# A change to a kernel

A Trainium2 kernel in raw Bass. Each change is traced through the code before it is run; then its result is given, and at the end why.

## The inputs

From the reference program:

~~~python
D_MODEL = 1024
BATCH = 1
SEQ = 256
DEPTH = 1
CHUNK = 64
PLE_DIM = 256
BRANCH_WIDTH = D_MODEL // 2
N_BRANCH = 4
SG_BLOCK = 128
SG_GROUPS = 4
SG_WIDTH = BRANCH_WIDTH
GLA_HEADS = 4
GLA_DK = 64
GLA_DV = BRANCH_WIDTH // GLA_HEADS
GLA_RANK = 16
GLA_TAU = 16.0
ATT_HEADS = 8
ATT_HD = BRANCH_WIDTH // ATT_HEADS
ATT_BAND = 9
MAX_REL = 256
REL_TABLE = CHUNK + MAX_REL
CONV_WIDTH = BRANCH_WIDTH
CONV_K = 31
D_FF = 4 * D_MODEL
EPS = 1e-6
NEG_INF = -1e30
IN_SPLITS = (SG_WIDTH, SG_WIDTH,
             GLA_HEADS * GLA_DK, GLA_HEADS * GLA_DK, GLA_HEADS * GLA_DV, GLA_HEADS * GLA_DV, GLA_RANK,
             ATT_HEADS * ATT_HD, ATT_HEADS * ATT_HD, ATT_HEADS * ATT_HD,
             CONV_WIDTH, CONV_WIDTH)
IN_COLS = 2 * SG_WIDTH + 2 * GLA_HEADS * GLA_DK + 2 * GLA_HEADS * GLA_DV + GLA_RANK + 3 * ATT_HEADS * ATT_HD + 2 * CONV_WIDTH
M_HEADS = 4
M_HEAD_DIM = 128
M_WIDTH = M_HEADS * M_HEAD_DIM
M_CONV = 4
M_CHUNK = 64
A_HEADS = 8
A_HEAD_DIM = 64
N_MOD = 6
def setup_inputs(seed=0):
    out = dict(first_inputs(seed))
    for name, value in second_inputs(seed + 1).items():
        if name != "x":
            out[name + "_2"] = value
    return out
def setup_inputs(seed=0):
    import zlib
    import numpy as np
    out = dict(_drawn_inputs(seed))
    spreads = {}
    factors = {'sg_ln_g': 4.262,
     'sg_ln_b': 8.0,
     'gla_b_a': 4.42,
     'gla_norm_g': 3.788,
     'conv_dw_b': 4.11,
     'conv_ln_g': 3.356,
     'conv_ln_b': 8.0,
     'b_gate': 8.0,
     'norm3_g': 8.0,
     'b_ple_gate': 8.0,
     'ada_b_2': 2.75,
     'norm1_g_2': 8.0,
     'norm2_g_2': 8.0,
     'normf_g_2': 26.611,
     'conv_b_2': 175.21,
     'm_norm_g_2': 31.552}
    for name, (base, spread) in spreads.items():
        noise = np.random.default_rng([zlib.crc32(name.encode()), seed]).standard_normal(out[name].shape)
        drawn = base * np.exp(spread * noise) if base else spread * noise
        out[name] = jnp.asarray(drawn.astype(out[name].dtype))
    for name, factor in factors.items():
        out[name] = (out[name] * factor).astype(out[name].dtype)
    return out
~~~

## The kernel

This version passes the check below. Parts that the changes do not touch are left out, as marked.

~~~python
from contextlib import ExitStack
import numpy as np
import concourse.bass as bass
from concourse import mybir
F32 = mybir.dt.float32
F32R = mybir.dt.float32r
I32 = mybir.dt.int32
ALU = mybir.AluOpType
ACT = mybir.ActivationFunctionType
AXX = mybir.AxisListType.X
D = 1024
T = 256
KD = 8
# ... lines 14 to 16 left out
EPS = 1e-6
# ... lines 18 to 88 left out
    off, at = {}, 0
# ... lines 90 to 119 left out
def slab_ends():
    out, u = {}, 0
    for name, (kind, w, lead, c0, m, K) in zip(NAMES, plan()):
# ... lines 123 to 127 left out
        else:
            u += m // 128 * K
# ... lines 130 to 135 stand in the diff
    "sg": ([14, 14], [8, 11, 12, 15, 16, 22, 24, 25, 26], [9, 23, 24]),
    "gla": ([19, 25, 28, 30, 32, 32, 34, 39], [20, 22, 24, 27, 29, 31, 36, 38, 41, 43],
            [20, 21, 22, 25, 33, 34, 37, 39, 42]),
    "att": ([n for h in range(4) for n in (44 + 6 * h, 48 + 6 * h, 50 + 6 * h)],
            [n for h in range(4) for n in (45 + 6 * h, 47 + 6 * h, 51 + 6 * h)],
# ... lines 141 to 151 stand in the diff
    "rope": [186, 188, 190, 192],
    "att2": [n for h in range(4) for n in (196 + 5 * h, 197 + 5 * h, 199 + 5 * h)] + [215],
# ... lines 154 to 159 left out
    def up(self, *name, by=1):
        self.n += by
        for each in (name if isinstance(name[0], tuple) else (name,)):
            self.value[each] = self.n
        return self.h, by
    def at(self, *name):
        return self.h, self.value[name] if self.fixed else 0
# ... lines 167 to 171 left out
    def wait_ge(self, h, value):
        if self.seen.get(h.name, 0) < value:
            self.seen[h.name] = value
            self.engine.wait_ge(h, value)
# ... lines 176 to 180 left out
def build(nc, A, out):
    ctx = ExitStack()
    COFF, NCOL = columns()
    PLAN = dict(zip(NAMES, plan()))
# ... lines 185 to 187 left out
    for name, after in STEPS.items():
        for of, each in zip(steps, after if isinstance(after, tuple) else (after,) * 3):
# ... lines 190 to 195 stand in the diff
        every = []
        def signals(names):
            of = [Signal(ctx.enter_context(nc.semaphore(name))) for name in names.split()]
            every.extend(of)
            return of
# ... lines 201 to 203 left out
        cols = sb("cols", [128, NCOL])
        mats = sb("mats", [128, NMAT])
        ones = sb("ones", [128, 128])
        cosT = sb("cosT", [128, T])
        sinT = sb("sinT", [128, T])
        H = sb("H", [128, KD, T])
        Ahi = sb("Ahi", [128, KD, T], F32R)
        Alo = sb("Alo", [128, KD, T], F32R)
        mod = sb("mod", [128, 48])
        modg = sb("modg", [128, 24])
        shb = sb("shb", [128, 8])
        t512 = [sb(f"t512_{i}", [128, 512]) for i in range(2)]
        nrm = sb("nrm", [128, 5 * T])
        acc, aw, std = nrm[:, 0:T], nrm[:, T:2 * T], nrm[:, 2 * T:3 * T]
        rbc, rbc2 = nrm[:, 3 * T:4 * T], nrm[:, 4 * T:5 * T]
        hv = [t512[i][:, j * T:(j + 1) * T] for i in range(2) for j in range(2)]
        banks = [ctx.enter_context(nc.psum_tensor(f"bank{i}", [128, 512], F32)) for i in range(8)]
        p1 = ExitStack()
        s1 = lambda name, shape, dt=F32: sb(name, shape, dt, p1)
        TB = s1("TB", [128, 8, 384])
        bc1 = s1("bc1", [128, 1792])
        sgw = s1("sgw", [128, 4, 128])
        wa2 = s1("wa2", [16, 256])
        gates = s1("gates", [128, 8, T])
        merged = s1("merged", [128, 8, T])
        u_t = merged[:, 0:4, :]
# ... lines 230 to 235 stand in the diff
        gq = s1("gq", [128, 2, T])
        gr = s1("gr", [128, 4, T])
        aT = nrm[:, 0:T]
        la = s1("la", [128, 2, 256])
        lb = s1("lb", [128, 2, 256])
        aq = s1("aq", [128, 4, T])
        ak = s1("ak", [128, 4, T])
        av = s1("av", [128, 2, 512])
# ... lines 244 to 250 stand in the diff
        P1 = s1("P1", [128, 2, 384])
        stat2 = s1("stat2", [128, 16])
        p1.close()
        p2 = ExitStack()
# ... lines 255 to 271 stand in the diff
        s3 = lambda name, shape, dt=F32: sb(name, shape, dt, p3)
# ... lines 273 to 279 left out
        ifg = s3("ifg", [128, T])
# ... lines 281 to 311 left out
        ident = mat("I")
        pairv = lambda b: b[:, :].rearrange("p (j t) -> p j t", j=2)
        flat = lambda t, p: t[:, 2 * p:2 * p + 2, :].rearrange("p a t -> p (a t)")
        half = lambda j: slice(j * T, (j + 1) * T)
# ... lines 316 to 320 left out
        x_in = signals("x0 x1 x2 x3")
        ar_in = signals("ar0 ar1 ar2")
        g1_in, cols_in, mats_in, bc1_in, sgw_in, wa2_in, tb_in, pos_in, pT_in, bc2_in, stored = signals(
            "g1 cols_l mats_l bc1_l sgw_l wa2_l tb_l pos_l pT_l bc2_l stored")
        hi, lo_v, mm, drained_s, drained_v = signals("hi lo_v mm drained_s drained_v")
        sq, added, summed, root, rstd = signals("sq added summed root rstd")
        ones_v, pad_g, sgm_g, tbm_g, mpad_g = signals("ones_v pad_g sgm_g tbm_g mpad_g")
        xh_s, xh_v = signals("xh_s xh_v")
        xa_m, xa_s, xa_v = signals("xa_m xa_s xa_v")
        xb_m, xb_s, xb_v = signals("xb_m xb_s xb_v")
# ... lines 331 to 334 left out
        emb_s, emb_v, emb_m = signals("emb_s emb_v emb_m")
        conv_v, conv_s, conv_pe = signals("conv_v conv_s conv_pe")
        sg_v, sg_s, sg_pe = signals("sg_v sg_s sg_pe")
        gla_v, gla_s, gla_pe = signals("gla_v gla_s gla_pe")
        att_v, att_s, att_pe = signals("att_v att_s att_pe")
# ... lines 340 to 346 stand in the diff
        ml_v, ml_s, ml_pe, rope_v, rope_pe = signals("ml_v ml_s ml_pe rope_v rope_pe")
        mo_s, gab_s, merge2_v, merge2_s = signals("mo_s gab_s merge2_v merge2_s")
        zg_v, zg_s, fg_s, out_v = signals("zg_v zg_s fg_s out_v")
# ... lines 350 to 356 left out
        def sync_program(sp):
            w = Waiting(sp)
            def load_slab(s):
                if s >= NRAW:
                    w.wait_ge(*hi.at(s - NRAW))
                    w.wait_ge(*low(s - NRAW))
                sp.dma_start(raw[:, s % NRAW, :], A["stream"][s]).then_inc(*raw_in[s % NRAW].up(s, by=16))
            def fetch(n):
# ... lines 365 to 371 stand in the diff
                fetch(1)
                for n in range(48):
                    fetch(n + 2)
                    yield
            tasks = {"ada": ada()}
            def load_x(p):
                sp.dma_start(H[:, 2 * p:2 * p + 2, :], A["xT"][:, 2 * p:2 * p + 2, :]).then_inc(*x_in[p].up("in", by=16))
            load_x(0)
# ... lines 380 to 385 stand in the diff
            load_slab(2)
            sp.dma_start(cols[:, 8:NCOL], A["cols"][:, 8:NCOL]).then_inc(*cols_in.up("in", by=16))
            load_slab(3)
            load_slab(4)
            sp.dma_start(mats[:, :], A["mats"]).then_inc(*mats_in.up("in", by=16))
            for s in range(5, 7):
                load_slab(s)
            for name in NAMES:
                if name == "gq":
                    sp.dma_start(TB[:, :, :], A["TB"]).then_inc(*tb_in.up("in", by=16))
                if name == "ff1":
                    w.wait_ge(*mm.at("wo", 3))
                    sp.dma_start(posi, A["pos"]).then_inc(*pos_in.up("in", by=16))
# ... lines 399 to 405 stand in the diff
                        continue
# ... lines 407 to 413 stand in the diff
                        sp.dma_start(bc1[:, :], A["bc1"]).then_inc(*bc1_in.up("in", by=16))
                        sp.dma_start(sgw[:, :, :], A["sgw"]).then_inc(*sgw_in.up("in", by=16))
                        sp.dma_start(wa2[:, :], A["wa2"]).then_inc(*wa2_in.up("in", by=16))
            for p in range(4):
                w.wait_ge(*out_v.at(p))
                sp.dma_start(out[:, 2 * p:2 * p + 2, :], H[:, 2 * p:2 * p + 2, :]).then_inc(*stored.up(p, by=16))
            w.wait_ge(*stored.at(3))
        def tensor_program(pe):
            w = Waiting(pe)
            def total(tag, b):
                w.wait_ge(*ones_v.at("set"))
                w.wait_ge(*added.at(tag, 3))
                pe.matmul(banks[b][:, 0:T], ones[:, :], acc, start=True, stop=True).then_inc(*summed.up(tag))
            def r1():
                w.wait_ge(*ones_v.at("set"))
                w.wait_ge(*added.at("r1", 3))
                for tt in range(2):
                    for j in range(2):
                        i = pe.matmul(banks[5][:, tt:tt + 1], t512[0][:, j * T + tt * 128:j * T + tt * 128 + 128],
                                      ones[:, 0:1], start=j == 0, stop=j == 1)
                i.then_inc(*summed.up("r1c"))
                for j in range(2):
                    i = pe.matmul(banks[3][:, 0:T], ones[:, :], t512[0][:, half(j)], start=j == 0, stop=j == 1)
                i.then_inc(*summed.up("r1"))
                yield
            def conv():
                w.wait_ge(*att_v.at("lo", 3))
                for ct in range(4):
                    w.wait_ge(*conv_v.at("tap", 30, ct))
                    i = pe.matmul(banks[3][:, 0:T], ones[:, :], cv[:, ct, :], start=ct == 0, stop=ct == 3)
                i.then_inc(*conv_pe.up("mean"))
                yield
                w.wait_ge(*conv_s.at("sq"))
                for ct in range(4):
                    i = pe.matmul(banks[3][:, 0:T], ones[:, :], ypad[:, ct, 0:T], start=ct == 0, stop=ct == 3)
                i.then_inc(*conv_pe.up("var"))
# ... lines 450 to 515 left out
            def att():
                for hp in range(4):
# ... lines 518 to 531 left out
                    for hf in range(2):
                        b, sp = banks[6 + hf], pbuf[hf][0]
# ... lines 534 to 541 left out
                    if hp:
                        w.wait_ge(*att_v.at("lo", hp - 1))
                    for hf in range(2):
                        h, pt = 2 * hp + hf, pbuf[hf][1]
                        o = banks[3][64 * hf:64 * hf + 64, 0:T]
                        w.wait_ge(*att_s.at("p", hp, hf))
                        pe.matmul(o, av[:, 0, h * 64:(h + 1) * 64], pt[:, 0:256], start=True, stop=False,
                                  skip_group_check=True)
# ... lines 550 to 571 stand in the diff
                for tt in range(2):
                    i = pe.transpose(banks[3][:, tt * 128:tt * 128 + 128], ifg[:, tt * 128:(tt + 1) * 128], ident)
                i.then_inc(*ifg_pe.up("t"))
                for _ in range(4):
# ... lines 576 to 581 left out
            def mlstm():
# ... lines 583 to 626 left out
            def rope():
                for p in range(4):
                    b = banks[5 + p % 2]
                    w.wait_ge(*drained("aqk", p))
                    if p >= 2:
                        w.wait_ge(*rope_v.at("m", p - 2))
                    for j in range(2):
                        i = pe.matmul(b[:, j * T:(j + 1) * T], mat("RT"), a8[:, 2 * p + j, :], start=True, stop=True)
                    i.then_inc(*rope_pe.up(p))
                    yield
            def att2():
                for hp in range(4):
# ... lines 639 to 652 left out
                    for hf in range(2):
                        b, sp = banks[5 + hf], pbuf2[hf][0]
# ... lines 655 to 662 left out
                    else:
                        w.wait_ge(*root.at("A"))
                    for hf in range(2):
# ... lines 666 to 668 left out
                        pe.matmul(o, av2[:, 0, h * 64:(h + 1) * 64], pt[:, 0:256], start=True, stop=False,
# ... lines 670 to 677 stand in the diff
                    w.wait_ge(*xh_v.at(k))
                    return Yhi[1 + k // 4][:, k % 4, :], Ylo[1 + k // 4][:, k % 4, :]
                if name == "br0":
                    w.wait_ge(*sg_s.at("hi", k // 2))
                    w.wait_ge(*sg_v.at("lo", k // 2))
                    return Yhi[0][:, k, :], Ylo[0][:, k, :]
                if name == "br1":
                    w.wait_ge(*gla_s.at("hi", k))
# ... lines 686 to 798 left out
            for name in NAMES[1:]:
                kind, _, _, _, m, K = PLAN[name]
                if kind == "T":
                    bs = [bank(name, tt) for tt in range(2)]
                    for k in range(K):
                        xh, xl = ready(name, k)
                        wh, wl = weights(m // 128)
                        for tt in range(2):
# ... lines 807 to 811 left out
                            if of:
                                i.then_inc(*mm.up(*of))
# ... lines 814 to 817 left out
                for p in range(-(-m // 2)):
                    nt = min(2, m - 2 * p)
                    b = bank(name, p)
# ... lines 821 to 827 stand in the diff
                        os = [b[:, half(j)] for j in range(2)]
                    for k in range(K):
                        xh, xl = ready(name, k)
                        for j in range(nt):
# ... lines 832 to 839 left out
                            if of:
                                i.then_inc(*mm.up(*of))
                            if u % SLAB == 0 and not last:
# ... lines 843 to 850 stand in the diff
                if name == "ple":
                    total("r3", 3)
                if name == "dn":
                    total("r5", 3)
        def vector_program(v):
# ... lines 856 to 866 left out
            def add_squares(tag, p, t):
                w.wait_ge(*sq.at(tag, p))
                if p:
                    w.wait_ge(*added.at(tag, p - 1))
                    v.tensor_tensor(acc, acc, t[:, 0:T], ALU.add).then_inc(*added.up(tag, p, 0))
                    w.wait_ge(*added.at(tag, p, 0))
                    v.tensor_tensor(acc, acc, t[:, T:2 * T], ALU.add).then_inc(*added.up((tag, p)))
                else:
                    v.tensor_tensor(acc, t[:, 0:T], t[:, T:2 * T], ALU.add).then_inc(*added.up((tag, p)))
            def reciprocal(tag, dst):
                w.wait_ge(*root.at(tag))
                v.reciprocal(dst, std).then_inc(*rstd.up(tag))
# ... lines 879 to 907 left out
            def r1():
                w.wait_ge(*root.at("r1c"))
                v.reciprocal(stat[:, 10:12], stat[:, 8:10]).then_inc(*rstd.up("r1c"))
                reciprocal("r1", rbc)
                yield
            def xa():
                w.wait_ge(*rstd.at("r1"))
                yield from split_x(lambda k: col("n1g", k), rbc, xa_m, xa_s, xa_v,
                                   lambda k: Ahi[:, k, :], lambda k: Alo[:, k, :])
# ... lines 917 to 925 left out
                            v.tensor_scalar(o, y, c, col("cb", ct), ALU.mult, ALU.add).then_inc(*conv_v.up("tap", j, ct))
# ... lines 927 to 973 left out
                        v.tensor_tensor(ov, bv, bias, ALU.add).then_inc(*sg_v.up("add", gp, n))
# ... lines 975 to 1069 left out
            def att():
                w.wait_ge(*tbm_g.at("set"))
                for hp in range(4):
                    scores(hp, 4, pbuf, stat2, lambda h: TB[:, h, :], att_v, att_s, att_pe)
                    yield
                    weigh(hp, pbuf, stat2, att_v, att_s)
                    yield
                    w.wait_ge(*att_s.at("hi", hp))
                    v.tensor_tensor(Ylo[1][:, hp, :], banks[3][:, 0:T], Yhi[1][:, hp, :].bitcast(F32), ALU.subtract
                                    ).then_inc(*att_v.up("lo", hp))
                    yield
            def att2():
                for hp in range(4):
                    scores(hp, 5, pbuf2, stat3, lambda h: mat("CM", 384), att2_v, att2_s, att2_pe)
                    yield
                    weigh(hp, pbuf2, stat3, att2_v, att2_s)
                    yield
                    yield
                    w.wait_ge(*att2_s.at("hi", hp))
                    v.tensor_tensor(Yalo[:, hp, :], t512[1 - hp % 2][:, 0:T], Yahi[:, hp, :].bitcast(F32),
                                    ALU.subtract).then_inc(*att2_v.up("lo", hp))
            def trig():
# ... lines 1092 to 1099 left out
                for dst, shift in ((sinT, 0.0), (cosT, hp)):
# ... lines 1101 to 1117 left out
                    w.wait_ge(*trig_v.at("top", shift))
                    v.tensor_scalar(o, o, -3.1415925, None, ALU.max).then_inc(*trig_v.up("angle", shift))
# ... lines 1120 to 1143 stand in the diff
                for i, (sc, gn) in enumerate(((8, "m1g"), (32, "m2g"))):
                    o = modg[:, 8 * i:8 * i + 8]
# ... lines 1146 to 1157 stand in the diff
            def x4():
# ... lines 1159 to 1167 stand in the diff
                                           op0=ALU.mult, op1=ALU.mult).then_inc(*res_v.up("fin", k))
                    if k % 2:
                        yield
            def mconv():
                w.wait_ge(*mpad_g.at("set"))
# ... lines 1173 to 1296 left out
            def rope():
                for p in range(4):
# ... lines 1299 to 1312 left out
                    if p < 2:
# ... lines 1314 to 1321 stand in the diff
                                              in1=hi_[:, k, 0:T].bitcast(F32), op0=ALU.mult, op1=ALU.subtract)
            def gain(tag, p, of):
                w.wait_ge(*(drained_v if tag == "wo" else res_v).at(tag, p))
# ... lines 1325 to 1327 left out
            def ahead(tag, p, g, hi_, lo_):
                w.wait_ge(*(drained_v if tag == "wo2" else res_v).at(tag, p))
                for k in (2 * p, 2 * p + 1):
                    w.wait_ge(*ah_s.at(tag, k))
                    scaled_low(k, g(k), hi_, lo_).then_inc(*ah_v.up((tag, k)))
            def shift(tag, src, hi_, lo_):
                for c in (T, T + 1):
                    w.wait_ge(*shift_s.at(tag, c))
# ... lines 1336 to 1355 stand in the diff
                if name == "br0":
# ... lines 1357 to 1407 left out
            def after_pair(name, p, b):
# ... lines 1409 to 1431 left out
                elif name == "ff2":
# ... lines 1433 to 1441 left out
                    add_squares("r3", p, t512[0])
                elif name == "pg":
                    t = araw[:, p % 3, 0:512]
                    w.wait_ge(*mm.at(name, p))
                    w.wait_ge(*rstd.at("r3"))
# ... lines 1447 to 1460 stand in the diff
                elif name == "mv":
                    w.wait_ge(*mm.at(name, p))
                    w.wait_ge(*bc2_in.at("in"))
                    v.tensor_tensor(mv[:, p, :], b[:, :], bc2[:, :], ALU.add).then_inc(*drained_v.up((name, p)))
                elif name == "pa":
                    w.wait_ge(*mm.at(name, p))
# ... lines 1467 to 1501 left out
            def after(name):
                if name == "ff1":
                    w.wait_ge(*emb_s.at("hi"))
# ... lines 1505 to 1520 stand in the diff
                    fin_b(1)
                if name == "pm":
                    shift("wo2", mod[:, 24:32], hi0, lo0)
# ... lines 1524 to 1552 left out
            v.tensor_tensor(t512[0][:, :], t512[0][:, :], t512[1][:, :], ALU.add).then_inc(*added.up("r1", 1))
            w.wait_ge(*sq.at("r1", 3))
            v.tensor_tensor(scr[:, 0:512], scr[:, 0:512], scr[:, 512:1024], ALU.add).then_inc(*added.up("r1", 2))
            w.wait_ge(*added.at("r1", 2))
            v.tensor_tensor(t512[0][:, :], t512[0][:, :], scr[:, 0:512], ALU.add).then_inc(*added.up("r1", 3))
# ... lines 1558 to 1570 left out
        def scalar_program(a):
# ... lines 1572 to 1581 left out
            def square(tag, p, t):
                a.activation(t, H[:, 2 * p:2 * p + 2, :], ACT.Square).then_inc(*sq.up((tag, p)))
# ... lines 1584 to 1612 left out
            def xa():
                yield from split_x(xa_m, xa_s, lambda k: Ahi[:, k, :])
# ... lines 1615 to 1690 left out
            def att():
                for hp in range(4):
                    exps(hp, pbuf, stat2, att_v, att_s)
                    yield
                    turned(hp, 6, pbuf, att_s, att_pe)
                    yield
                    w.wait_ge(*att_pe.at("o", hp, 1))
                    a.activation(Yhi[1][:, hp, :], banks[3][:, 0:T], ACT.Copy).then_inc(*att_s.up("hi", hp))
                    yield
            def att2():
                for hp in range(4):
# ... lines 1702 to 1707 left out
                    if hp >= 2:
                        w.wait_ge(*att2_v.at("lo", hp - 2))
                    w.wait_ge(*att2_pe.at("o", hp, 1))
                    a.activation(t, banks[7][:, 0:T], ACT.Identity, bias=col("bav", hp)).then_inc(*att2_s.up("o", hp))
                    w.wait_ge(*att2_s.at("o", hp))
# ... lines 1713 to 1736 stand in the diff
            def mconv():
                for p in range(4):
                    yield
                    yield
                    w.wait_ge(*mqk_v.at(p, 3, 1))
                    m = mqk[:, 2 * p:2 * p + 2, :]
                    a.activation(m, m, ACT.Silu).then_inc(*mqk_s.up(p))
                    yield
            def ifg_task():
                w.wait_ge(*ifg_v.at("ift"))
                a.activation(lf[:, :, :], ift[:, :, 4:8], ACT.Abs).then_inc(*ifg_s.up("abs"))
                yield
                w.wait_ge(*ifg_s.at("abs"))
                a.activation(lf[:, :, :], lf[:, :, :], ACT.Exp, scale=-1.0).then_inc(*ifg_s.up("exp"))
                yield
                w.wait_ge(*ifg_s.at("exp"))
                a.activation(lf[:, :, :], lf[:, :, :], ACT.Ln, bias=1.0).then_inc(*ifg_s.up("ln"))
                yield
            def mlstm():
                for hp in range(2):
# ... lines 1757 to 1775 left out
                    for i in range(2):
                        w.wait_ge(*ml_pe.at("n", hp, i))
                        a.activation(hsc[:, i, 0, :], banks[3 + i][:, 0:T], ACT.Sqrt, scale=1.0 / 128, bias=col("eps")
                                     ).then_inc(*ml_s.up("root", hp, i))
                    yield
                    for i in range(2):
                        h = 2 * hp + i
                        w.wait_ge(*ml_v.at("y", h))
# ... lines 1784 to 1790 stand in the diff
                for k in (2 * p, 2 * p + 1):
                    a.activation(Ahi[:, k, :], H[:, k, :], ACT.Copy, scale=col(of, k)).then_inc(*ga_s.up((tag, k)))
            def ahead(tag, p, g, hi_):
                w.wait_ge(*(drained_v if tag == "wo2" else res_v).at(tag, p))
                w.wait_ge(*mod_v.at("gg"))
                for k in (2 * p, 2 * p + 1):
                    a.activation(hi_[:, k, 0:T], H[:, k, :], ACT.Copy, scale=g(k)).then_inc(*ah_s.up((tag, k)))
# ... lines 1798 to 1813 left out
            def after_pair(name, p, b):
# ... lines 1815 to 1863 left out
                elif name == "ple":
                    w.wait_ge(*emb_v.at("lo"))
                    copied(name, p, b[:, :], ple[:, pair, :], ACT.Copy)
                elif name == "pg":
                    t = araw[:, p % 3, 0:512]
                    w.wait_ge(*drained_v.at(name, p))
                    for j in range(2):
# ... lines 1871 to 1879 stand in the diff
                    a.activation(std, banks[6][:, 0:T], ACT.Sqrt, scale=1.0 / D, bias=col("eps2")
                                 ).then_inc(*aw_s.up("root"))
                elif name == "mq1":
                    w.wait_ge(*mm.at(name, p))
# ... lines 1884 to 1926 left out
            def after(name):
# ... lines 1928 to 1959 left out
                if name == "zu0":
# ... lines 1961 to 1967 left out
                    a.activation(flat(Uhi, 0), sg_[:, 0, :], ACT.Copy).then_inc(*xu_s.up(0))
                if name == "dn":
                    square_root("r5", 3)
            def first_high(k):
                w.wait_ge(*x_in[k // 2].at("in"))
# ... lines 1973 to 1979 stand in the diff
                c = slice(q * 512, q * 512 + 512)
                w.wait_ge(*first_in[q].at("in"))
                a.activation(whi[:, 0, c], raw[:, 0, c], ACT.Copy).then_inc(*hi.up(("half", q), (q - 1,)))
# ... lines 1983 to 2001 left out
        def gpsimd_program(g):
            w = Waiting(g)
            g.memset(ypad[:, :, 0:30], 0.0).then_inc(*pad_g.up("set"))
            w.wait_ge(*pad_g.at("set"))
            w.wait_ge(*sgw_in.at("in"))
            g.memset(sgw[64:128, :, 0:64], 0.0).then_inc(*sgm_g.up("set"))
            w.wait_ge(*sgm_g.at("set"))
            w.wait_ge(*tb_in.at("in"))
            g.memset(TB[0:64, :, 64:128], NEG).then_inc(*tbm_g.up("first"))
            w.wait_ge(*tbm_g.at("first"))
# ... lines 2012 to 2018 stand in the diff
        for program, _ in programs:
# ... lines 2020 to 2081 left out
    half = 32
# ... lines 2083 to 2127 left out
    A = {n: nc.dram_tensor("in_" + n, a.shape, mybir.dt.from_np(a.dtype), kind="ExternalInput").ap()
         for n, a in arrays.items()}
# ... lines 2130 to 2134 left out
~~~

## The check

Each version is built for the chip and then run in the instruction-level simulator with its race detector on. The run must end, and the outputs must be finite and agree with the reference within bounds. A version can fail by a data race, a semaphore race, a deadlock, NaN or inf, wrong values, a read of memory that it has not written, or a refusal by the build. The simulator fills memory that was never written with NaN and refuses most reads of bytes that still belong to an earlier tile.

## Change 1, to the kernel above

~~~diff
--- before.py
+++ after.py
@@ -130,6 +130,8 @@
             if u % SLAB == 0:
                 out[name, 0] = out[name, 1] = u // SLAB - 1
     return out
+ADA = [66, 68, 70, 72, 74, 77, 79, 81] + [97 + i * 13 // 10 for i in range(40)]
+SUMS = [ADA[8 * b + 7] + 1 for b in range(6)]
 STEPS = {
     "r1": ([3], [4], [3, 5]),
     "xa": ([], [5, 6, 7, 8, 9], [5, 6, 7, 8]),
@@ -141,11 +143,13 @@
             [n for h in range(4) for n in (45 + 6 * h, 48 + 6 * h, 50 + 6 * h)]),
     "conv": ([73, 77], [*(n for n in range(18, 72) if n not in (36, 41, 63, 64)), 75, 79, 80, 81, 82, 83],
              [73, 75, 77, 79, 80, 81, 82]),
-    "trig": [98, 100, 102, 104, 106, 108],
-    "ada": [97 + b + b // 4 for b in range(48)] + [157, 158, 159, 160, 160.5, 161, 161.5],
-    "r2": [98, 99, 100],
+    "trig": ([], [98, 100, 102, 104, 106, 108], [104, 110]),
+    "ada": ([], ADA, [58]),
+    "sums": (SUMS, [n + 1 for n in SUMS] + [SUMS[5] + 3], []),
+    "r2": ([98], [100, 101], [98]),
     "xb": [172, 173, 174, 174],
-    "final": [179, 182, 185, 188, 191],
+    "A": ([181], [177, 178, 180, 184], [175, 178, 179, 182]),
+    "final": ([], [185, 187, 189, 191], []),
     "mconv": [*range(175, 187)],
     "ifg": [181, 182, 183, 184, 186],
     "mlstm": [186, 187, 189, 192, 193, 194, 200, 201, 202, 204, 207, 208, 209, 209],
@@ -190,6 +194,9 @@
             for n in each:
                 of.setdefault(n, []).append(name)
     pe_steps, v_steps, s_steps = steps
+    sp_steps = {}
+    for n in ADA:
+        sp_steps.setdefault(n, []).append("ada")
     with ctx:
         def sb(name, shape, dt=F32, c=ctx):
             return c.enter_context(nc.sbuf_tensor(name, shape, dt))
@@ -230,6 +237,7 @@
         vt = merged[:, 4:8, :].rearrange("p (a b) t -> p a (b t)", a=2)
         Yhi = [s1(f"Yhi{i}", [128, 4, T], F32R) for i in range(3)]
         Ylo = [s1(f"Ylo{i}", [128, 4, T], F32R) for i in range(3)]
+        St = s1("St", [128, 4, 2, 128])
         Zhi, Zlo = (Yhi[1], Yhi[2]), (Ylo[1], Ylo[2])
         gk = s1("gk", [128, 2, 256])
         gv = s1("gv", [128, 2, 512])
@@ -244,7 +252,6 @@
         ypad = s1("ypad", [128, 4, 30 + T])
         cv = s1("cv", [128, 4, T])
         cg = s1("cg", [128, 4, T])
-        St = s1("St", [128, 4, 2, 128])
         dec = s1("dec", [128, 2, 4])
         stat = s1("stat", [128, 16])
         scr = s1("scr", [128, 1024])
@@ -255,17 +262,19 @@
         s2 = lambda name, shape, dt=F32: sb(name, shape, dt, p2)
         Fhi = s2("Fhi", [128, 32, T], F32R)
         Flo = s2("Flo", [128, 32, T], F32R)
-        aacc = s2("aacc", [128, 6 * D])
+        Bhi = s2("Bhi", [128, 2, T], F32R)
         araw = s2("araw", [128, 3, 1024])
-        csil = s2("csil", [128, 8])
-        Bhi = s2("Bhi", [128, 2, T], F32R)
+        aacc0 = s2("aacc0", [128, 1024])
+        aacc1 = s2("aacc1", [128, 1024])
         Blo = s2("Blo", [128, 2, T], F32R)
         ple = s2("ple", [128, 8, T])
         ftmp = s2("ftmp", [128, 512])
         p2.close()
         posi, ki = ple[:, 0, :].bitcast(I32), ple[:, 1, :].bitcast(I32)
         ang, kf, pT = ple[:, 2, :], ple[:, 3, :], ple[:, 4:6, :]
-        g2 = modg[:, 16:24]
+        g2, csil = modg[:, 16:24], shb
+        aacc = (aacc0, aacc1)
+        aw2 = nrm[:, 0:2 * T]
         xb_ = Fhi[:, :, :].rearrange("p a t -> p (a t)")[:, 0:16 * (T + 2)].rearrange("p (h k t) -> p h k t", h=2, k=8)
         hib, lob = xb_[:, 0], xb_[:, 1]
         p3 = ExitStack()
@@ -340,7 +349,7 @@
         att2_v, att2_s, att2_pe = signals("att2_v att2_s att2_pe")
         gate_s, merge_v, merge_s = signals("gate_s merge_v merge_s")
         res_v, trig_v, trig_s = signals("res_v trig_v trig_s")
-        ada_v, ada_s, ada_pe, mod_v = signals("ada_v ada_s ada_pe mod_v")
+        ada_v, ada_s, ada_pe, red_v, mod_v, mod_s = signals("ada_v ada_s ada_pe red_v mod_v mod_s")
         r2_v, aw_v, aw_pe, aw_s, rb_v = signals("r2_v aw_v aw_pe aw_s rb_v")
         shift_s, shift_v, mqk_v, mqk_s = signals("shift_s shift_v mqk_v mqk_s")
         fin_v, fin_s, ifg_v, ifg_s, ifg_pe = signals("fin_v fin_s ifg_v ifg_s ifg_pe")
@@ -365,7 +374,11 @@
                 if n < 48:
                     if n >= 3:
                         w.wait_ge(*ada_v.at(n - 3))
-                    sp.dma_start(araw[:, n % 3, :], A["ada"][n // 6, :, (n % 6) * 1024:(n % 6) * 1024 + 1024]
+                    else:
+                        w.wait_ge(*gla_s.at("hi", 3))
+                        w.wait_ge(*gla_v.at("lo", 3))
+                        w.wait_ge(*gla_pe.at("o", 1))
+                    sp.dma_start(araw[:, n % 3, :], A["ada"][n % 8, :, (n // 8) * 1024:(n // 8) * 1024 + 1024]
                                  ).then_inc(*ar_in[n % 3].up(n, by=16))
             def ada():
                 fetch(0)
@@ -380,6 +393,8 @@
             for q in range(2):
                 c = slice(q * 512, q * 512 + 512)
                 sp.dma_start(raw[:, 0, c], A["stream"][0][:, c]).then_inc(*first_in[q].up("in", by=16))
+                if q == 0:
+                    load_x(1)
             load_slab(1)
             load_x(2)
             load_x(3)
@@ -399,7 +414,7 @@
                     sp.dma_start(pT, A["pT"]).then_inc(*pT_in.up("in", by=16))
                 if name == "mq0":
                     w.wait_ge(*mm.at("pg", 3))
-                    w.wait_ge(*added.at("A", 3))
+                    w.wait_ge(*aw_v.at(3))
                     sp.dma_start(bc2[:, :], A["bc2"]).then_inc(*bc2_in.up("in", by=16))
                 for what, n in EVENTS[name]:
                     if what == "pair":
@@ -407,7 +422,7 @@
                     for s in ((7, 8) if n == 1 else (n + 7,)):
                         if n >= 1 and n == int(n) and s < NS:
                             load_slab(int(s))
-                    for task in v_steps.get(n, ()):
+                    for task in sp_steps.get(n, ()):
                         if task in tasks:
                             next(tasks[task], None)
                     if n == 7:
@@ -550,22 +565,27 @@
                         pe.matmul(o[:, 128:256], av[:, 1, h * 64:(h + 1) * 64], pt[:, 256:384], start=False,
                                   stop=True, skip_group_check=True).then_inc(*att_pe.up("o", hp, hf))
                     yield
-            def ada():
-                for _ in range(48):
-                    yield
-                for g in range(12):
-                    b = banks[4 + g % 4]
-                    w.wait_ge(*ada_v.at(42 + g // 2))
-                    if g >= 4:
-                        w.wait_ge(*ada_v.at("red", g - 4))
-                    for j in range(4):
-                        c = (4 * g + j) * 128
-                        i = pe.transpose(b[:, j * 128:(j + 1) * 128], aacc[:, c:c + 128], ident)
-                    i.then_inc(*ada_pe.up(g))
-                    if g % 2:
-                        yield
+            def sums():
+                for cb in range(6):
+                    w.wait_ge(*mats_in.at("in"))
+                    w.wait_ge(*ada_v.at(8 * cb + 7))
+                    if cb:
+                        w.wait_ge(*red_v.at(cb - 1))
+                    else:
+                        w.wait_ge(*att_s.at("p", 3, 1))
+                    for j in range(8):
+                        i = pe.transpose(banks[6 + j // 4][:, j % 4 * 128:j % 4 * 128 + 128],
+                                         aacc[cb % 2][:, j * 128:j * 128 + 128], ident)
+                    i.then_inc(*ada_pe.up(cb))
+                    yield
             def r2():
                 total("r2", 3)
+                yield
+            def normed():
+                w.wait_ge(*added.at("A", 3))
+                for j in range(2):
+                    i = pe.matmul(banks[7][:, 0:T], ones[:, :], t512[0][:, half(j)], start=j == 0, stop=j == 1)
+                i.then_inc(*summed.up("A"))
                 yield
             def ifg_task():
                 w.wait_ge(*drained("mif", 0))
@@ -670,8 +690,8 @@
                                   skip_group_check=True)
                         pe.matmul(o[:, 128:256], av2[:, 1, h * 64:(h + 1) * 64], pt[:, 256:384], start=False,
                                   stop=True, skip_group_check=True).then_inc(*att2_pe.up("o", hp, hf))
-            tasks = {"r1": r1(), "conv": conv(), "sg": sg(), "gla": gla(), "att": att(), "ada": ada(), "r2": r2(),
-                     "ifg": ifg_task(), "mlstm": mlstm(), "rope": rope(), "att2": att2()}
+            tasks = {"r1": r1(), "conv": conv(), "sg": sg(), "gla": gla(), "att": att(), "sums": sums(), "r2": r2(),
+                     "A": normed(), "ifg": ifg_task(), "mlstm": mlstm(), "rope": rope(), "att2": att2()}
             def ready(name, k):
                 if name in UNNORMED:
                     w.wait_ge(*xh_s.at(k))
@@ -821,7 +841,7 @@
                     if wide:
                         second = 5 if (name, p) in (("mq0", 1), ("zu0", 0)) else 4
                         os = [b[:, 0:T + 2], banks[second][:, 0:T + 2]]
-                        w.wait_ge(*(ada_v.at("red", 11) if name == "mq0" else ml_s.at("root", 1, 1)))
+                        w.wait_ge(*(red_v.at(5) if name == "mq0" else ml_s.at("root", 1, 1)))
                         if name == "zu0":
                             w.wait_ge(*att2_s.at("p", 3, 0))
                     else:
@@ -843,8 +863,9 @@
                                 tick()
                     if (name, p) == ("mq0", 0):
                         w.wait_ge(*aw_v.at(3))
-                        pe.matmul(banks[6][:, 0:T], ones[:, :], aw, start=True, stop=True).then_inc(*aw_pe.up("aw"))
-                        total("A", 7)
+                        for j in range(2):
+                            i = pe.matmul(banks[6][:, 0:T], ones[:, :], aw2[:, half(j)], start=j == 0, stop=j == 1)
+                        i.then_inc(*aw_pe.up("aw"))
                     if (name, p) == ("zg0", 0):
                         total("r4", 3)
                     tick()
@@ -1120,24 +1141,30 @@
                     yield
             def ada():
                 w.wait_ge(*ada_s.at("c"))
-                for n in range(48):
-                    k, cb, i = n // 6, n % 6, n % 3
-                    o = aacc[:, cb * 1024:(cb + 1) * 1024]
-                    w.wait_ge(*ar_in[i].at(n))
-                    if k == 0:
-                        v.tensor_scalar(o, araw[:, i, :], csil[:, k:k + 1], None, ALU.mult).then_inc(*ada_v.up(n))
-                    else:
-                        w.wait_ge(*ada_v.at(n - 6))
-                        v.scalar_tensor_tensor(out=o, in0=araw[:, i, :], scalar=csil[:, k:k + 1], in1=o,
-                                               op0=ALU.mult, op1=ALU.add).then_inc(*ada_v.up(n))
-                    yield
-                for g in range(12):
-                    w.wait_ge(*ada_pe.at(g))
-                    v.tensor_reduce(mod[:, 4 * g:4 * g + 4], banks[4 + g % 4][:, :].rearrange("p (a c) -> p a c", a=4),
-                                    AXX, ALU.add).then_inc(*ada_v.up("red", g))
-                    if g % 2:
+                for cb in range(6):
+                    for k in range(8):
+                        n, o = 8 * cb + k, aacc[cb % 2][:, :]
+                        w.wait_ge(*ar_in[n % 3].at(n))
+                        if k == 0:
+                            if cb >= 2:
+                                w.wait_ge(*ada_pe.at(cb - 2))
+                            elif cb:
+                                w.wait_ge(*mm.at("wo", 3))
+                            v.tensor_scalar(o, araw[:, n % 3, :], csil[:, k:k + 1], None, ALU.mult).then_inc(*ada_v.up(n))
+                        else:
+                            w.wait_ge(*ada_v.at(n - 1))
+                            v.scalar_tensor_tensor(out=o, in0=araw[:, n % 3, :], scalar=csil[:, k:k + 1], in1=o,
+                                                   op0=ALU.mult, op1=ALU.add).then_inc(*ada_v.up(n))
                         yield
-                w.wait_ge(*ada_v.at("red", 11))
+            def sums():
+                for cb in range(6):
+                    w.wait_ge(*ada_pe.at(cb))
+                    for j in range(2):
+                        i = v.tensor_reduce(mod[:, 8 * cb + 4 * j:8 * cb + 4 * j + 4],
+                                            banks[6 + j][:, :].rearrange("p (a c) -> p a c", a=4), AXX, ALU.add)
+                    i.then_inc(*red_v.up(cb))
+                    yield
+                w.wait_ge(*red_v.at(5))
                 v.tensor_tensor(mod[:, :], mod[:, :], cols[:, COFF["adab"]:COFF["adab"] + 48], ALU.add
                                 ).then_inc(*mod_v.up("mod"))
                 w.wait_ge(*mod_v.at("mod"))
@@ -1146,12 +1173,20 @@
                     v.tensor_scalar(o, mod[:, sc:sc + 8], 1.0, None, ALU.add).then_inc(*mod_v.up("one", i))
                     w.wait_ge(*mod_v.at("one", i))
                     v.tensor_tensor(o, o, cols[:, COFF[gn]:COFF[gn] + 8], ALU.mult).then_inc(*mod_v.up("gain", i))
+                fg = cols[:, COFF["fg"]:COFF["fg"] + 8]
+                w.wait_ge(*mod_v.at("gain", 0))
+                v.tensor_tensor(modg[:, 0:8], modg[:, 0:8], fg, ALU.mult).then_inc(*mod_v.up("gg"))
+                yield
             def r2():
-                yield
+                fg = cols[:, COFF["fg"]:COFF["fg"] + 8]
+                v.tensor_tensor(g2, fg, fg, ALU.mult).then_inc(*mod_v.up("fg2"))
+                w.wait_ge(*mod_v.at("fg2"))
+                v.tensor_scalar(g2, g2, EPS, None, ALU.add).then_inc(*mod_v.up("g2"))
                 reciprocal("r2", rbc)
                 yield
                 w.wait_ge(*rstd.at("r2"))
                 v.tensor_tensor(rbc2, rbc, rbc, ALU.mult).then_inc(*r2_v.up("sq"))
+                yield
             def xb():
                 w.wait_ge(*rb_v.at("rb"))
                 yield from split_shifted(lambda k: modg[:, k:k + 1], lambda k: mod[:, k:k + 1], rbc2, xb_m, xb_s, xb_v)
@@ -1159,9 +1194,18 @@
                 w.wait_ge(*rstd.at("r4"))
                 yield from split_shifted(lambda k: modg[:, 8 + k:9 + k], lambda k: mod[:, 24 + k:25 + k], rbc,
                                          x4_m, x4_s, x4_v)
+            def normed():
+                w.wait_ge(*sq.at("A", 1))
+                v.tensor_tensor(t512[0][:, :], t512[0][:, :], t512[1][:, :], ALU.add).then_inc(*added.up("A", 1))
+                yield
+                for p in (2, 3):
+                    w.wait_ge(*added.at("A", p - 1))
+                    w.wait_ge(*sq.at("A", p))
+                    v.tensor_tensor(t512[0][:, :], t512[0][:, :], t512[1][:, :], ALU.add).then_inc(*added.up("A", p))
+                    yield
+                reciprocal("A", rbc)
+                yield
             def final():
-                reciprocal("A", rbc)
-                yield
                 w.wait_ge(*rstd.at("A"))
                 for k in range(8):
                     v.scalar_tensor_tensor(out=H[:, k, :], in0=H[:, k, :], scalar=col("fg", k), in1=rbc,
@@ -1314,8 +1358,8 @@
                         w.wait_ge(*rope_v.at("sum", p))
                         v.tensor_scalar(a, a, 0.125, None, ALU.mult).then_inc(*rope_v.up("done", p))
                     yield
-            tasks = {"r1": r1(), "xa": xa(), "conv": conv(), "sg": sg(), "gla": gla(), "att": att(), "trig": trig(), "ada": ada(),
-                     "r2": r2(), "xb": xb(), "final": final(), "mconv": mconv(), "ifg": ifg_task(), "mlstm": mlstm(),
+            tasks = {"r1": r1(), "xa": xa(), "conv": conv(), "sg": sg(), "gla": gla(), "att": att(), "trig": trig(), "ada": ada(), "sums": sums(),
+                     "r2": r2(), "xb": xb(), "A": normed(), "final": final(), "mconv": mconv(), "ifg": ifg_task(), "mlstm": mlstm(),
                      "rope": rope(), "att2": att2(), "x4": x4()}
             def scaled_low(k, g, hi_, lo_, tile=None):
                 return v.scalar_tensor_tensor(out=lo_[:, k, 0:T], in0=H[:, k if tile is None else tile, :], scalar=g,
@@ -1336,20 +1380,14 @@
                     v.tensor_tensor(lo_[:, :, c], src, hi_[:, :, c].bitcast(F32), ALU.subtract
                                     ).then_inc(*shift_v.up(tag, c))
             def weighted(p):
-                t = araw[:, p % 2, 512:1024]
-                w.wait_ge(*sq.at("A", p))
-                for j in range(2):
-                    k = 2 * p + j
-                    if k:
-                        w.wait_ge(*aw_v.at("k", k - 1))
-                        i = v.scalar_tensor_tensor(out=aw, in0=t[:, half(j)], scalar=g2[:, k:k + 1], in1=aw,
-                                                   op0=ALU.mult, op1=ALU.add)
+                if p:
+                    w.wait_ge(*sq.at("aw", p))
+                    if p > 1:
+                        w.wait_ge(*aw_v.at(p - 1))
                     else:
-                        w.wait_ge(*mod_v.at("g2"))
                         w.wait_ge(*summed.at("r3"))
-                        i = v.tensor_scalar(aw, t[:, half(j)], g2[:, k:k + 1], None, ALU.mult)
-                    i.then_inc(*aw_v.up(("k", k), (p,)))
-                add_squares("A", p, t)
+                    v.tensor_tensor(aw2, araw[:, 0, 512:1024] if p == 1 else aw2, araw[:, p % 2, 512:1024], ALU.add
+                                    ).then_inc(*aw_v.up(p))
             def gate_pair(name, p, b):
                 g, mg = gates[:, 2 * p:2 * p + 2, :], merged[:, 2 * p:2 * p + 2, :]
                 w.wait_ge(*gate_s.at(name[2], p // 2))
@@ -1447,14 +1485,17 @@
                     for j in range(2):
                         i = v.tensor_tensor(t[:, half(j)], b[:, half(j)], rbc, ALU.mult)
                     i.then_inc(*drained_v.up((name, p)))
+                    if p:
+                        ahead("pg", p - 1, lambda k: modg[:, k:k + 1], hib, lob)
+                        weighted(p - 1)
                     w.wait_ge(*emb_s.at("pg", p))
                     v.tensor_tensor(ple[:, pair, :], ple[:, pair, :], t.rearrange("p (j t) -> p j t", j=2), ALU.mult
                                     ).then_inc(*emb_m.up(p))
                     w.wait_ge(*emb_m.at(p))
                     v.tensor_tensor(H[:, pair, :], H[:, pair, :], ple[:, pair, :], ALU.add).then_inc(*res_v.up(name, p))
-                    ahead("pg", p, lambda k: modg[:, k:k + 1], hib, lob)
-                    if p:
-                        weighted(p - 1)
+                    if p == 3:
+                        ahead("pg", p, lambda k: modg[:, k:k + 1], hib, lob)
+                        weighted(p)
                 elif (name, p) == ("mq0", 0):
                     w.wait_ge(*aw_s.at("root"))
                     v.reciprocal(rbc2, std).then_inc(*rb_v.up("rb"))
@@ -1505,16 +1546,7 @@
                     v.tensor_tensor(Blo[:, :, :], pT, Bhi[:, :, :].bitcast(F32), ALU.subtract).then_inc(*emb_v.up("lo"))
                 if name == "ple":
                     reciprocal("r3", rbc)
-                    fg = cols[:, COFF["fg"]:COFF["fg"] + 8]
-                    v.tensor_tensor(g2, fg, fg, ALU.mult).then_inc(*mod_v.up("fg2"))
-                    w.wait_ge(*mod_v.at("fg2"))
-                    v.tensor_scalar(g2, g2, EPS, None, ALU.add).then_inc(*mod_v.up("g2"))
-                    w.wait_ge(*mod_v.at("gain", 1))
-                    v.tensor_tensor(modg[:, 0:8], modg[:, 0:8], fg, ALU.mult).then_inc(*mod_v.up("gg"))
-                    w.wait_ge(*mod_v.at("gg"))
                     shift("pg", mod[:, 0:8], hib, lob)
-                if name == "pg":
-                    weighted(3)
                 if name == "mq0":
                     next(tasks["xb"], None)
                     fin_b(0)
@@ -1713,24 +1745,30 @@
                     a.activation(Yahi[:, hp, :], t, ACT.Copy).then_inc(*att2_s.up("hi", hp))
             def trig():
                 for dst, shift, name in ((sinT, 0.0, "sin"), (cosT, float(np.float32(np.pi / 2)), "cos")):
-                    yield
-                    yield
                     w.wait_ge(*trig_v.at("angle", shift))
                     a.activation(dst[:, :], dst[:, :], ACT.Sin).then_inc(*trig_s.up(name))
                     yield
             def ada():
-                w.wait_ge(*mm.at("wo", 3))
                 a.activation(csil[:, :], cols[:, COFF["c"]:COFF["c"] + 8], ACT.Silu).then_inc(*ada_s.up("c"))
                 yield
             def r2():
-                yield
                 square_root("r2", 3)
+                w.wait_ge(*mod_v.at("g2"))
+                a.activation(g2, g2, ACT.Sqrt).then_inc(*mod_s.up("g2"))
                 yield
             def xb():
                 yield from split_shifted(lambda k: mod[:, k:k + 1], xb_m, xb_s)
             def x4():
                 yield from split_shifted(lambda k: mod[:, 24 + k:25 + k], x4_m, x4_s)
-            def final():
+            def normed():
+                w.wait_ge(*xb_v.at(7))
+                square("A", 0, t512[0][:, :])
+                square("A", 1, t512[1][:, :])
+                yield
+                for p in (2, 3):
+                    w.wait_ge(*added.at("A", p - 1))
+                    square("A", p, t512[1][:, :])
+                    yield
                 w.wait_ge(*rb_v.at("rb"))
                 square_root("A", 7)
                 yield
@@ -1784,7 +1822,7 @@
                         a.activation(Ymhi[:, h, :], hsc[:, i, 1, :], ACT.Copy).then_inc(*ml_s.up("hi", h))
                     yield
             tasks = {"r1": r1(), "xa": xa(), "conv": conv(), "sg": sg(), "gla": gla(), "att": att(), "trig": trig(), "ada": ada(),
-                     "r2": r2(), "xb": xb(), "final": final(), "mconv": mconv(), "ifg": ifg_task(), "mlstm": mlstm(),
+                     "r2": r2(), "xb": xb(), "A": normed(), "mconv": mconv(), "ifg": ifg_task(), "mlstm": mlstm(),
                      "att2": att2(), "x4": x4()}
             def gain(tag, p, of):
                 w.wait_ge(*(drained_v if tag == "wo" else res_v).at(tag, p))
@@ -1871,9 +1909,13 @@
                         i = a.activation(t[:, half(j)], t[:, half(j)], ACT.Sigmoid, bias=col("bple", 2 * p + j))
                     i.then_inc(*emb_s.up("pg", p))
                     ahead("pg", p, lambda k: modg[:, k:k + 1], hib)
+                    w.wait_ge(*mod_s.at("g2"))
                     if p >= 2:
-                        w.wait_ge(*added.at("A", p - 2))
-                    square("A", p, araw[:, p % 2, 512:1024])
+                        w.wait_ge(*aw_v.at(p - 1))
+                    for j in range(2):
+                        i = a.activation(araw[:, p % 2, 512 + j * T:512 + (j + 1) * T], H[:, 2 * p + j, :], ACT.Square,
+                                         scale=g2[:, 2 * p + j:2 * p + j + 1])
+                    i.then_inc(*sq.up("aw", p))
                 elif (name, p) == ("mq0", 0):
                     w.wait_ge(*rstd.at("r3"))
                     w.wait_ge(*aw_pe.at("aw"))
@@ -1973,7 +2015,8 @@
                 a.activation(Yhi[1 + k // 4][:, k % 4, :], H[:, k, :], ACT.Copy, scale=col("n1g", k)
                              ).then_inc(*xh_s.up(k))
             a.dma_start(cols[:, 0:8], A["cols"][:, 0:8]).then_inc(*g1_in.up("in", by=16))
-            a.dma_start(H[:, 2:4, :], A["xT"][:, 2:4, :]).then_inc(*x_in[1].up("in", by=16))
+            w.wait_ge(*ones_v.at("set"))
+            a.activation(stat[:, 14:15], ones[:, 0:1], ACT.Copy)
             w.wait_ge(*g1_in.at("in"))
             for q in range(2):
                 first_high(q)
@@ -2012,7 +2055,7 @@
             g.memset(TB[0:64, :, 320:384], NEG).then_inc(*tbm_g.up("set"))
             w.wait_ge(*tbm_g.at("set"))
             w.wait_ge(*mm.at("pg", 3))
-            w.wait_ge(*added.at("A", 3))
+            w.wait_ge(*aw_v.at(3))
             g.memset(mpad[:, :, 0:3], 0.0).then_inc(*mpad_g.up("set"))
         programs = ((sync_program, nc.sync), (tensor_program, nc.tensor), (vector_program, nc.vector),
                     (scalar_program, nc.scalar), (gpsimd_program, nc.gpsimd))
~~~

### Trace

1. The hunks in diff order.
- `ADA` and `SUMS` are added. `STEPS` is redone for trig, ada, sums, r2, A and final. `sp_steps` is added.
- `St` moves ahead of `gk`. In the second layout `Bhi`, `araw`, `aacc0`, `aacc1` and `Blo` are reordered. `csil` becomes `shb`, and `aw2` is `nrm[:, 0:2T]`.
- Signals `red_v` and `mod_s` are new.
- Sync: `fetch` goes block by block with gla waits, x1 is loaded from sync, and the bc2 wait becomes `aw_v.at(3)`.
- Tensor: `sums` uses banks 6 and 7, `normed` uses bank 7, and the aw total is taken as two matmuls in bank 6.
- Vector: `ada`, `sums`, `r2`, `normed`, `weighted` and the pg order change.
- Scalar: Silu comes early, `g2` gets a Sqrt, squares are scaled by `g2`, `normed` is added, and one warm-up activation writes `stat[:, 14:15]`.
- GpSimd: the memset of `mpad` waits on `aw_v.at(3)`.

2. Overlay, in bytes from the common base.
- First layout: TB 12288, bc1 to 19456, sgw to 21504, wa2 to 22528, gates to 30720, merged to 38912, Yhi to 51200, Ylo to 63488, St to 67584. Then gk, gv, gq and gr reach 79872, la and lb reach 83968, aq reaches 88064.
- Second layout: Fhi and Flo to 65536, Bhi to 67584, araw to 79872, aacc0 to 83968, aacc1 to 88064.
- So araw covers exactly gk, gv, gq and gr, aacc0 covers la and lb, and aacc1 covers aq. Growth is negative: two 4 KiB accumulators replace 24 KiB.

3. Does the early DMA write araw while gla still reads? For n = 0, 1, 2 `fetch` waits on `gla_s.at("hi", 3)`, `gla_v.at("lo", 3)` and `gla_pe.at("o", 1)`. Vector then waits on `ar_in` before touching aacc0. Printed gla steps end at 43, and the fetch starts at 66. These final signals order the gla operands; gla's body is left out.

4. aacc1 is first written at n = 8, after `w.wait_ge(*mm.at("wo", 3))`. The attention reads of aq feed wo, so that write is late enough. For cb 2, `ada_pe.at(0)` protects aacc0; for cb 5, `ada_pe.at(3)` protects aacc1.

5. The araw ring. Sync at 66 issues 0, 1 and 2. At 68 it issues 3 after `ada_v.at(0)`, which vector raises at 66. In a middle trip, n = 24 goes to slot 0 after `ada_v.at(21)`. The last fetch is 47, in slot 2, after 44; 48 and 49 fall out at `if n < 48`. Semaphores are per slot, as the Trainium skill's DMA page advises: one per in-flight buffer. The DRAM index `n % 8`, `n // 8` matches `csil[:, k]` and block cb.

6. `sums` steps. SUMS = 82, 107, 117, 127, 138, 148. Vector runs at 83, 108, 118, 128, 139, 149, and at 151 for the tail: six yields and then a seventh resume. Tensor at 107 waits for `ada_v` 15, done at vector 106, and for `red_v.at(0)`, done at 83. Vector's n = 24 at 117 needs `ada_pe.at(1)` from 107. No cycle appears.

7. Do banks 6 and 7 collide? Block 0 waits on `att_s.at("p", 3, 1)`, the last copy out of them. Later blocks wait on `red_v.at(cb - 1)`, signalled by the second reduce. mq0 waits on `red_v.at(5)` before the aw matmul uses bank 6. The assignment in `bank()` is left out.

8. r2. Scalar at step 98 runs `square_root("r2", 3)` and then waits on `mod_v.at("g2")`, which vector raises only at step 100. Can vector reach 100? Its printed steps 98 to 100 (trig, ada) wait on `ar_in`, `ada_v`, `trig_v` and posi, none of them scalar work after 98. Step 100 raises g2 before `reciprocal`, whose root is already queued on scalar. But an ff1 pair may fall between these steps, and so may the weight splits. If vector there waits for scalar work queued after 98, both stop. Those handlers are left out, so this stays open as the main hazard.

9. g2 algebra. fg² + EPS, then Sqrt; the scaled Square gives H²(fg² + EPS), the old weighted sum. `ahead` waits on `mod_v.at("gg")` on scalar, and vector's `ahead` follows `ah_s`.

10. pg pairs. Scalar pair 2 overwrites the upper half of araw slot 0 after `aw_v.at(1)`. Vector raises that in pair 2 before its `emb_s` wait, using `sq.at("aw", 1)` from pair 1. In pair 3, vector's `weighted(2)` comes early and `weighted(3)` comes after res_v; scalar waits on `aw_v.at(2)` in between. No circular wait. aw2 overlays acc, and its first write waits on `summed.at("r3")`. Both halves are written before tensor waits on `aw_v.at(3)`.

11. A. Scalar 175 squares pairs 0 and 1 after `xb_v.at(7)`, and vector 177 adds them. Scalar 178 follows `added` 1, vector 178 adds pair 2, scalar 179 follows `added` 2, and vector 180 adds pair 3. Tensor 181, scalar 182 and vector 184 follow. H is first changed at 185, after rstd. t512[1] is rewritten only after the add that read it.

12. Small pieces. x1 is still loaded once on `x_in[1]`. The warm-up reads `ones` after `ones_v`. csil in shb is written at scalar 58 and read until 147; shb's own users and the ordering of scalar's `cols` read are left out. Trig on scalar at 104 and 110 follows vector at 102 and 108. The bc2 and mpad writes wait on `aw_v.at(3)`, vector's last araw read.

13. Weighing. The overlays, ring, banks and pg exchange each close at a printed wait. The riskiest new access is the early DMA into araw over the gla operands, closed by `w.wait_ge(*gla_pe.at("o", 1))` and its two companions. The forward wait in step 8 could become a deadlock, but no printed line completes the cycle. The forecast is a pass, with deadlock the leading alternative.

Verdict before the run: it passes the check (chance of passing: 62 in 100).

### Result

The version deadlocked.

~~~text
DeadlockException: Deadlock detected!
simulate(): machine quiescent with 6 timeline(s) still parked — deadlock:
  Core 0: DVE waits for ACT, ACT waits for DVE.
  Core 0: DVE is stuck at I-10299 (EventSemaphore, just before kernel.py:886): hi (Sem125) is 104 and must be >= 105. ACT I-12399 (Activation, kernel.py:1613) would add 1, but comes 2 instructions after I-12396, where ACT is stuck; 194 more instructions would add to it.
  Core 0: ACT is stuck at I-12396 (Activation, kernel.py:1757): mod_v (Sem188) is 0 and must be >= 2. DVE I-10310 (TensorTensor, kernel.py:1182) would add 1, but comes 7 instructions after I-10299, where DVE is stuck; 7 more instructions would add to it.
  Core 0: PE is stuck at I-3883 (EventSemaphore, just before kernel.py:854): hi (Sem125) is 104 and must be >= 105. ACT I-12399 (Activation, kernel.py:1613) would add 1, but comes 2 instructions after I-12396, where ACT is stuck; 194 more instructions would add to it.
  Core 0: PL is stuck at I-13473 (EventSemaphore, just before kernel.py:2059): mm (Sem127) is 107 and must be >= 177. PE I-3907 (Matmult, kernel.py:857) would add 1, but comes 24 instructions after I-3883, where PE is stuck; 200 more instructions would add to it.
  Core 0: SP is stuck at I-406 (EventSemaphore, just before kernel.py:372): hi (Sem125) is 104 and must be >= 105. ACT I-12399 (Activation, kernel.py:1613) would add 1, but comes 2 instructions after I-12396, where ACT is stuck; 194 more instructions would add to it.
~~~

## Trying a fix

Step 8 names this fault: ACT at 98 waits for mod_v ≥ 2, DVE's g2 at step 100, while DVE still needs hi 105, two ACT instructions later. The repair must move the g2 Sqrt behind the work that brings DVE to step 100.

~~~diff
--- before.py
+++ after.py
@@ -147,5 +147,5 @@
     "ada": ([], ADA, [58]),
     "sums": (SUMS, [n + 1 for n in SUMS] + [SUMS[5] + 3], []),
-    "r2": ([98], [100, 101], [98]),
+    "r2": ([98], [100, 101], [98, 112]),
     "xb": [172, 173, 174, 174],
     "A": ([181], [177, 178, 180, 184], [175, 178, 179, 182]),
@@ -1754,4 +1754,5 @@
             def r2():
                 square_root("r2", 3)
+                yield
                 w.wait_ge(*mod_v.at("g2"))
                 a.activation(g2, g2, ACT.Sqrt).then_inc(*mod_s.up("g2"))
~~~

The root stays at 98, as DVE's reciprocal at 100 needs it, while the wait for g2 moves twelve steps past that point. ACT can therefore raise hi to 105 and beyond first. The Sqrt still precedes the pg squares, which wait on mod_s. No memory is added. The risk is a second fault hidden until now, in the reuse of shb or t512 or in the normed exchange, since those handlers are partly left out. Chance of passing: 77 in 100.

The patched version passed the check.

The pass confirms that the scalar wait at 98 closed the cycle; it does not prove 112 the smallest safe step, and the patched version was not run on a chip. It cures the fault and gives up only the early Sqrt, still ahead of the pg squares. "The repair must move the g2 Sqrt" is too strong: `mod_v.up("g2")` depends on no scalar signal in its printed lines, so forming g2 earlier on vector may be another repair.

## Why change 1 failed

The deciding rule comes from the code and the message: a wait must not stand ahead of work that its own producer needs. Before the change only vector's `weighted` waited on `g2`, and no printed scalar line did.

The Trainium skill's hang page gives an unsatisfiable set of semaphore waits as a cause, and its tensor engine page calls both queues strict FIFO. A chip would hang too (not run).

The trace in hindsight. Step 8 is where the forecast went wrong. It found the pair and the mechanism, then left them open, and step 13 ranked a pass above them. The assumption was that two steps of vector work need nothing newer from scalar.

The printed schedule argued against this. `load_slab(int(s))` stands at the integer steps from 1 on, while slabs last, and the sync program waits on both a `hi` and a `low` signal before it reuses a slot. Two steps therefore likely mean further splits on both engines.

Other new exchanges put the producer before the consumer: `trig` vector 102 before scalar 104, `sums` tensor 82 before vector 83, `A` vector 177 before scalar 178. Of the exchanges compared here, `r2` alone ran backwards. The patched version puts its consumer at scalar 112, after vector 100.

To carry over. When a change adds a wait to a task in a numbered step schedule, compare the step of the producer with that of the consumer. A consumer placed earlier blocks its in-order queue, so any per-step work the producer takes from that queue in between closes a cycle.
